# A change to a kernel

A Trainium2 kernel in raw Bass. Each change is traced through the code before it is run; then its result is given, and at the end why.

## The inputs

From the reference program:

~~~python
D_MODEL = 1024
BATCH = 1
SEQ = 512
DEPTH = 2
DEC_BATCH = 1
DEC_SEQ = 32
PAST_LEN = 1024
CHUNK = 64
Q_BLOCK = 128
N_MEM = 256
EPS = 1e-6
NEG_BIG = -1e30
EXP_CLIP = 80.0
FOX_HEADS = 8
FOX_DIM = 64
FOX_BIAS_INIT = 2.0
MLA_HEADS = 4
MLA_Q_RANK = 384
MLA_KV_RANK = 256
MLA_NOPE = 128
MLA_ROPE = 64
MLA_V = 128
ROPE_THETA = 10000.0
HG_HEADS = 4
HG_DK = 128
HG_DV = 128
X_HEADS = 4
X_DIM = 128
D_FF = 4 * D_MODEL
N_BRANCH = 3
BRANCH_W = 512
IN_SIZES = (FOX_HEADS * FOX_DIM, FOX_HEADS * FOX_DIM, FOX_HEADS * FOX_DIM, FOX_HEADS,
            MLA_Q_RANK, MLA_KV_RANK, MLA_ROPE,
            HG_HEADS * HG_DK, HG_HEADS * HG_DK, HG_HEADS * HG_DV, HG_HEADS * HG_DV,
            D_MODEL, D_MODEL, D_MODEL)
D_IN = sum(IN_SIZES)
kernel_name = 'hybrid_streaming_encoder_step'
~~~

The reference program's inputs, by name, type and shape:

~~~text
x_prompt: float32 [1, 512, 1024]
x_sample: float32 [1, 32, 1024]
cache_fox_k: float32 [2, 1, 1024, 8, 64]
cache_fox_v: float32 [2, 1, 1024, 8, 64]
cache_fox_logf: float32 [2, 1, 1024, 8]
cache_mla_ckv: float32 [2, 1, 1024, 256]
cache_mla_kpe: float32 [2, 1, 1024, 64]
state_hgrn: float32 [2, 1, 4, 128, 128]
cache_mem_k: float32 [2, 1, 256, 4, 128]
cache_mem_v: float32 [2, 1, 256, 4, 128]
mem_prompt: float32 [1, 256, 1024]
w_in: float32 [2, 1024, 7368]
b_fox: float32 [2, 8]
g_mla_q: float32 [2, 384]
w_mla_uq: float32 [2, 384, 768]
g_mla_kv: float32 [2, 256]
w_mla_ukv: float32 [2, 256, 1024]
g_hgrn_out: float32 [2, 128]
lb_hgrn: float32 [2, 512]
w_branch: float32 [2, 3, 512, 1024]
w_out: float32 [2, 1024, 1024]
w_xq: float32 [2, 1024, 512]
w_mem_k: float32 [2, 1024, 512]
w_mem_v: float32 [2, 1024, 512]
w_xo: float32 [2, 512, 1024]
w_up: float32 [2, 1024, 4096]
w_down: float32 [2, 4096, 1024]
g_norm: float32 [2, 6, 1024]
~~~

## The kernel

This version passes the check below. Parts that the changes do not touch are left out, as marked.

~~~python
from contextlib import ExitStack
import numpy as np
import concourse.bass as bass
from concourse import mybir
F32 = mybir.dt.float32
F32R = mybir.dt.float32r
U8 = mybir.dt.uint8
ALU = mybir.AluOpType
ACT = mybir.ActivationFunctionType
AX = mybir.AxisListType
P = 128
D_MODEL, SEQ, DEPTH, DEC_SEQ, PAST_LEN = 1024, 512, 2, 32, 1024
CHUNK, N_MEM, EPS, NEG_BIG, EXP_CLIP = 64, 256, 1e-6, -1e30, 80.0
FOX_HEADS, FOX_DIM = 8, 64
MLA_HEADS, MLA_Q_RANK, MLA_KV_RANK, MLA_NOPE, MLA_ROPE, MLA_V = 4, 384, 256, 128, 64, 128
ROPE_THETA = 10000.0
HG_HEADS, HG_DIM = 4, 128
X_HEADS, X_DIM = 4, 128
D_FF = 4 * D_MODEL
NT = SEQ + DEC_SEQ
HALF = NT // 2
TB = SEQ // P
KT = D_MODEL // P
MT = MLA_KV_RANK // P
QT = MLA_Q_RANK // P
# ... lines 26 to 32 stand in the diff
C_CKV = C_CQ + MLA_Q_RANK
C_KPE = C_CKV + MLA_KV_RANK
C_HQ = C_KPE + MLA_ROPE
C_HF, C_HI, C_HG = C_HQ + 512, C_HQ + 1024, C_HQ + 1536
C_GATE = C_HQ + 2048
K_ID, K_ONES, K_CAUSAL, K_CHUNK, K_SAMPLE, K_ROT = 0, 128, 256, 384, 512, 544
K_COS, K_SIN, K_RESET, K_SEL = 672, 672 + NT, 672 + 2 * NT, 672 + 3 * NT
K_HEAD = K_SEL + 256
K_END = K_HEAD + FOX_HEADS
V_NORM, V_CQ, V_CKV, V_HG, V_LB, V_ROWS = 0, 48, 51, 53, 54, 62
LEVELS = [64, 32, 16, 8, 4, 2, 1]
NL = len(LEVELS) + 1
LOW_ROWS = 32
BIG, SMALL = 2.0 ** 60, 2.0 ** -60
assert PAST_LEN % CHUNK == 0 and DEC_SEQ <= CHUNK
class Turns:
    def __init__(self):
        self.fills, self.uses, self.of, self.layer = {}, {}, {}, None
    def add(self, bank, name, parts=1):
        name = (self.layer, name)
        assert name not in self.of, name
# ... lines 54 to 60 stand in the diff
    "kpe": (1, 0), "qpe": (1, 1), "rot": (1, 2), ("mla", -1): (1, 3), ("mla", 1): (1, 4), ("mlas", "S"): (1, 5),
    ("mlas", "PV"): (1, 6), ("mla", "feat"): (1, 7),
    "hi": (2, 0), "hi 2": (2, 1), "kd": (2, 6), "hg": (2, 7)}
HG_GATE, HG_GATE_AT = 2, (4, 6)
def memory_name(i):
    return ("memk", "memv")[i // 4], i % 4
def weight_slots():
    s = []
    def w_in(col, n, name):
        s.extend(("w_in", 0, KT, col + P * i, P, [(name, i)]) for i in range(n))
    def gates(b):
        w_in_gate = C_GATE + D_MODEL * b
        s.extend(("w_in", 0, KT, w_in_gate + P * m, P, [("gate", b, m)]) for m in range(KT))
    def branch(b):
        for j in range(KT // 2):
            s.append((f"w_branch{b}", 0, 4, 256 * j, 256, [("br", b, 2 * j), ("br", b, 2 * j + 1)]))
            for i in MEMORY_AT.get((b, j), ()):
                memory(i)
    def memory(i):
        kind = ("memk", "memv")[i // 4]
        s.append(("w_mem_" + kind[3], 0, KT, P * (i % 4), P, [(kind, i % 4)]))
    w_in(C_FQ, 4, "fq"), w_in(C_FK, 4, "fk"), w_in(C_FF, 1, "ff"), w_in(C_FV, 4, "fv")
    gates(0), branch(0)
# ... lines 84 to 88 left out
    for n in range(KT):
        s.append(("w_out", 0, KT, P * n, P, [("out", n)]))
        for i in MEMORY_AT.get(("out", n), ()):
# ... lines 92 to 98 left out
SLOTS = weight_slots()
SLOT_OF = {name: n for n, s in enumerate(SLOTS) for name in s[5]}
N_SLOTS = len(SLOTS)
THIRDS = {("fq", 2): "TO", ("xq", 2): "TO", ("up", 0, 2): "TO",
# ... lines 103 to 112 left out
END_BANKS = ("T", "O", "A0", "A1")
def prompt_units(heads):
    return [(qb, h) for qb in range(TB) for h in range(heads)]
def plan_layer(t, count, layer):
    t.layer = layer
    def gemm(*names):
        for n in names:
            if n in THIRDS:
                t.add(THIRDS[n][0], (n, 0)), t.add(THIRDS[n][1], (n, 1))
                continue
            t.add(f"G{count['g'] % 2}", n)
            count["g"] += 1
    def tr(name):
        t.add("TO"[count["t"] % 2], name)
        count["t"] += 1
    def stat(k):
        t.add("A0", ("stat", k, 0)), t.add("A1", ("stat", k, 1))
    def tokens(kind):
        for tb in range(TB + 1):
            tr((kind, "tok", tb))
# ... lines 133 to 135 left out
    def attention(kind, heads):
        n = TB * heads
        gate((kind, -1))
        for i in range(n + 3):
            if i < n:
                t.add(SCORE_BANKS[i % 3], (kind, "S", i))
            if 2 <= i <= n + 1:
                gemm((kind, "PT", i - 2))
            if i >= 3 and (i - 3) % heads == 0:
                t.add("O", (kind, "O", (i - 3) // heads), heads)
            if i in PREPARED[kind]:
                gemm(PREPARED[kind][i])
            gate((kind, i))
    def sample(kind, banks=("A0", "A1", "T"), batches=3):
        for b in banks:
            t.add(b, (kind, "S", b))
        gate((kind, "S"))
        for j in range(batches):
            tr((kind, "PT", j))
        t.add("A0", (kind, "PV"))
        gate((kind, "PV"))
    def to_features(kind):
        for f in range(4):
            tr((kind, "feat", f))
        gate((kind, "feat"))
    def branch(b, memory=False):
        for j in range(KT // 2):
# ... lines 163 to 169 stand in the diff
    gemm(*[("fq", n) for n in range(4)], *[("fk", n) for n in range(4)], ("ff", 0), *[("fv", n) for n in range(4)])
# ... lines 171 to 178 stand in the diff
            t.add(b, (("foxs", g), "S", b))
        gate((("foxs", g), "S"))
        if g == 0:
            gemm(*[("foxs", 1, "KT", j) for j in range(4)])
        for j in range(3):
            tr((("foxs", g), "PT", j))
        t.add("A0", (("foxs", g), "PV"))
        gate((("foxs", g), "PV"))
    to_features("fox")
    branch(0)
    gemm(*[("cq", n) for n in range(QT)])
    gemm(("ckv", 0))
    stat(1)
    gemm(*[("ckv", n) for n in range(1, MT)], ("kpe", 0))
    gate("kpe")
    stat(2)
    t.add("A0", ("rot", 0, 0)), t.add("A1", ("rot", 0, 1))
    gemm(*[("qn", h) for h in range(4)], ("qpe", 0), ("qpe", 1))
    gate("qpe")
    for j in (1, 2):
        t.add("A0", ("rot", j, 0)), t.add("A1", ("rot", j, 1))
    gate("rot")
    tokens("ckv")
# ... lines 202 to 207 left out
    t.add("A1", ("mlas", "o"))
# ... lines 209 to 212 left out
    tokens("hi")
    for h in range(HG_HEADS + 1):
        for lv in range(NL):
            if h < HG_HEADS:
                gemm(("hgA", h, lv))
            if h and lv == HG_STEP_U:
                t.add("A0", ("hg", "U", h - 1)), t.add("A1", ("hg", "Us", h - 1))
            if h and lv == HG_STEP_O:
                tr(("hg", "O", h - 1)), tr(("hg", "Os", h - 1))
            if h < HG_HEADS and lv in HG_GATE_AT:
                a = HG_GATE_AT.index(lv)
                t.add(("A0", "A1")[a], (("gate", 2, HG_GATE + h), a))
        if h < HG_HEADS:
            tr(("hg", "kdT", h)), tr(("hg", "kdTs", h))
# ... lines 227 to 231 left out
    for n in range(KT):
        gemm(("out", n), *[memory_name(i) for i in MEMORY_AT.get(("out", n), ())])
    for kind in ("memk", "memv"):
        for b in range(MB):
            tr((kind, "tok", b))
# ... lines 237 to 245 left out
    for g in range(MLP_GROUPS):
        gemm(*[("up", g, n) for n in range(KT)])
        if g == MLP_GROUPS - 1 and layer + 1 < DEPTH:
            tr(("vec",))
        gemm(*[("down", g, n) for n in range(KT)])
    stat(7)
def plan_program():
# ... lines 253 to 255 left out
    for j in range(2 * (TB + 1)):
        t.add(END_BANKS[j % 4], ("x", j))
    t.add("T", ("vec",))
# ... lines 259 to 261 left out
    for j in range(2 * (TB + 1)):
        t.add(END_BANKS[j % 4], ("y", j))
    return t
def hybrid_encoder(nc, A, O):
    with ExitStack() as ctx:
# ... lines 267 to 281 left out
        raw = sb("w_raw", [P, RAW, KT * P])
        w_hi, w_lo = sb("w_hi", [P, SPLIT, KT * P], F32R), sb("w_lo", [P, SPLIT, KT * P], F32R)
        cst = sb("constants", [P, K_END])
# ... lines 285 to 297 left out
        M = alternatives(
            4 * RW,
            [("U", [P, KT, NT], F32)],
            [("fk_s", [DEC_SEQ, 512], F32), ("fo_tok", [P, TB, 512], F32), ("ncums", [FOX_HEADS, CACHED], F32),
             ("ncum_parts", [P, SEQ], F32R)])
        m_area = sb("m_area", [P, RW])
        R = alternatives(
# ... lines 305 to 308 left out
            [("fvT", [P, 4, NT], F32)],
# ... lines 310 to 322 left out
        S = alternatives(
            None,
            [("x_tok", [P, TB, D_MODEL], F32), ("xs_tok", [DEC_SEQ, D_MODEL], F32), ("mask32", [P, NL, P], F32)],
            [("fq", [P, FOX_HEADS, NT], F32), ("fk", [P, 4, NT], F32), ("fv_tok", [P, TB, 512], F32),
             ("fv_s", [DEC_SEQ, 512], F32), ("fk_tok", [P, TB, 512], F32),
             ("foS", [P, 4, DEC_SEQ], F32), ("fq_new", [P, FOX_HEADS, DEC_SEQ], F32),
             ("flogT", [FOX_HEADS, NT], F32), ("flogf", [P, TB + 1, FOX_HEADS], F32), ("clogf", [P, CB, FOX_HEADS], F32)],
            [("ckv", [P, MT, NT], F32), ("wukv", [P, MT, 1024], F32),
             ("qn", [P, 4, NT], F32), ("qpe", [P, 2, NT], F32), ("kn", [P, 4, SEQ], F32),
# ... lines 332 to 361 left out
        ident, ones = cst[:, K_ID:K_ID + P], cst[:, K_ONES:K_ONES + P]
        COS, SIN = cst[:, K_COS:K_COS + NT], cst[:, K_SIN:K_SIN + NT]
        SEL = cst[0:FOX_HEADS, K_SEL:K_SEL + 256]
# ... lines 365 to 367 left out
        raw_arrived = [sem(f"raw_arrived_{r}") for r in range(RAW)]
        high_split, weights_split = sem("high_split"), sem("weights_split")
        vector_chain, scalar_chain = sem("vector_chain"), sem("scalar_chain")
# ... lines 371 to 390 left out
        ident_loaded, consts_loaded = sem("ident_loaded"), sem("consts_loaded")
# ... lines 392 to 413 left out
        def emptied(eng, name, l=None):
            bank, _, uses, _ = turn(name, l)
            eng.wait_ge(EMPTIED[bank], uses + 1)
# ... lines 417 to 431 left out
        def pieces(name):
            if name in THIRDS:
                return [((name, a), bank_of((name, a))[:, 0:HALF], slice(a * HALF, (a + 1) * HALF)) for a in range(2)]
            return [(name, g_tile(name), slice(0, NT))]
# ... lines 436 to 458 left out
        def source(l, matrix, row, kt, col, cols):
            if matrix.startswith("w_branch"):
                w = A["w_branch"][l:l + 1, int(matrix[-1])]
            else:
                w = A["w_in" if matrix == "kpe" else matrix][l:l + 1]
            w = w.rearrange("a r c -> (a r) c")
            return w[row:row + P * kt, col:col + cols].rearrange("(k p) c -> p k c", p=P)
        def load_slot(sp, l, s):
            matrix, row, kt, col, cols, _ = SLOTS[s]
            at = N_SLOTS * l + s
            r = at % RAW
            if at >= RAW:
                sp.wait_ge(weights_split, at - RAW + 1)
            dst = raw[:, r, :].rearrange("p (k c) -> p k c", k=kt)
            src = source(l, matrix, row, kt, col, cols)
            if matrix == "kpe":
                sp.dma_start(dst[:, :, 0:MLA_ROPE], src).then_inc(raw_arrived[r], 16)
                sp.dma_start(dst[:, :, MLA_ROPE:P], src).then_inc(raw_arrived[r], 16)
            else:
                sp.dma_start(dst, src).then_inc(raw_arrived[r], 16)
        def raw_value(at):
            twice = [N_SLOTS * l + SLOT_OF["kpe", 0] for l in range(DEPTH)]
            return 16 * (at // RAW + 1) + 16 * sum(k <= at and k % RAW == at % RAW for k in twice)
        def load(eng, dst, src, key):
            eng.dma_start(dst, src).then_inc(DMA[key], 16)
        def layer_of(name, l):
            return A[name][l:l + 1]
        def sp_vectors(sp, l):
            v = layer_of("g_norm", l).rearrange("a g (t p) -> (a g t) p", p=P)
            load(sp, vecs[V_NORM:V_CQ, :], v, "vecs")
            load(sp, vecs[V_CQ:V_CKV, :], layer_of("g_mla_q", l).rearrange("a (t p) -> (a t) p", p=P), "vecs")
            load(sp, vecs[V_CKV:V_HG, :], layer_of("g_mla_kv", l).rearrange("a (t p) -> (a t) p", p=P), "vecs")
            load(sp, vecs[V_HG:V_LB, :], layer_of("g_hgrn_out", l), "vecs")
            load(sp, vecs[V_LB:V_ROWS, :], A["lb_hgrn"].rearrange("l (t p) -> (l t) p", p=P), "vecs")
        def sp_columns(sp, l):
            load(sp, bfox[:, :], layer_of("b_fox", l).rearrange("a h -> h a"), "columns")
            load(sp, lbsel[:, :], A["lb_select"][l:l + 1].rearrange("a p d -> (a p) d"), "columns")
# ... lines 496 to 502 stand in the diff
                        sp.wait_ge(x_ready, since(x_ready, 0))
                    else:
                        for j in range(2 * (TB + 1) - 4, 2 * (TB + 1)):
                            emptied(sp, ("x", j), l="in")
                    sp.dma_start(x_kept, x[:, :, :]).then_inc(DMA["x_out"], 16)
                if s == SLOT_OF["out", 4]:
                    emptied(sp, ("br", 2, KT - 1)), emptied(sp, ("br", 2, KT - 2))
                    sp.wait_ge(DMA["x_out"], since(DMA["x_out"], 16))
                    sp.dma_start(x[:, :, :], x_kept).then_inc(DMA["x_back"], 16)
                if l + 1 < DEPTH and s == SLOT_OF["up", 1, 0]:
                    sp_vectors(sp, l + 1), sp_columns(sp, l + 1)
        def split_slot(pool, l, s):
            at = N_SLOTS * l + s
            pool.wait_ge(raw_arrived[at % RAW], raw_value(at))
            if at >= SPLIT:
                filled(pool, last_piece(SLOTS[s - SPLIT][5][-1]), l=l - (s < SPLIT))
            nc.gpsimd.tensor_copy(w_hi[:, at % SPLIT, :], raw[:, at % RAW, :]).then_inc(high_split, 1)
            pool.wait_ge(high_split, at + 1)
            nc.gpsimd.tensor_tensor(w_lo[:, at % SPLIT, :], raw[:, at % RAW, :],
                                    w_hi[:, at % SPLIT, :].bitcast(F32), ALU.subtract).then_inc(weights_split, 1)
        def level_view(tile, lv):
            w = 2 * LEVELS[lv]
            return tile[:, 0:SEQ if w > DEC_SEQ else NT].rearrange("p (b w) -> p b w", w=w)
# ... lines 526 to 544 left out
        def pool_layer(pool, l):
            for s in range(N_SLOTS):
# ... lines 547 to 550 left out
        def slot_weights(pe, name):
            s = SLOT_OF[name]
            at = N_SLOTS * layer_now[0] + s
# ... lines 554 to 557 left out
            return [w[:, at % SPLIT, :].rearrange("p (k c) -> p k c", k=kt)[:, :, c:c + P] for w in (w_hi, w_lo)]
# ... lines 559 to 588 left out
        def norm_products(pe, k, names, hi, lo, base):
# ... lines 590 to 593 left out
            for t in range(KT):
                pe.wait_ge(h_lo_ready, since(h_lo_ready, base + t + 1))
                for name, G, (whi, wlo) in zip(names, banks, split):
                    for a in range(2):
                        c = slice(a * HALF, (a + 1) * HALF)
# ... lines 599 to 608 left out
        def half_product(pe, name, a, hi, lo):
            whi, wlo = slot_weights(pe, name)
            dst = bank_free(pe, (name, a))[:, 0:HALF]
            c = slice(a * HALF, (a + 1) * HALF)
# ... lines 613 to 638 left out
        def tokens(pe, kind, tiles):
            for tb in range(TB + 1):
                c0, c1 = (P * tb, P * tb + P) if tb < TB else (SEQ, NT)
                bank = bank_free(pe, (kind, "tok", tb))
                at = 0
                for tile in tiles:
                    rows = tile.shape[0]
                    last = pe.transpose(bank[0:c1 - c0, at:at + rows], tile[:, c0:c1], ident[0:rows, 0:rows])
                    at += rows
                last.then_inc(fill_sem((kind, "tok", tb)), 1)
# ... lines 649 to 654 left out
                    scores(pe, qb, h, dst).then_inc(fill_sem((kind, "S", i)), 1)
# ... lines 656 to 691 left out
        def memory_transposes(pe, j):
            if j == 0:
                pe.wait_ge(DMA["mem"], since(DMA["mem"], 16))
            transposes(pe, ("memT", j), [(S["mem_tok"][:, b, P * (2 * j + f):P * (2 * j + f) + P], 256 * f + P * b)
                                         for f in range(2) for b in range(MB)])
        def memory_products(pe, at):
            for i in MEMORY_AT.get(at, ()):
                if i == 0:
                    emptied(pe, ("memT", 3)), emptied(pe, ("memT", 2))
# ... lines 701 to 708 left out
                    for i in range(4):
                        memory_transposes(pe, i)
                memory_products(pe, (b, n // 2))
        def fox_cached_v(g):
            return R["fVc"] if g == 0 else S["fk_tok"][:, :, :].rearrange("p a (b c) -> p (a b) c", b=2)
        def chunks(name_banks):
            return list(zip(name_banks, (0, 512, 1024), (512, 1024, CACHED)))
        def pe_fox(pe):
            fq, fk = S["fq"], S["fk"]
            norm_products(pe, 0, (("fq", 0), ("fq", 1)), r_hi, r_lo, XG0)
            third_product(pe, ("fq", 2), r_hi, r_lo)
            gemm(pe, ("fq", 3), r_hi, r_lo)
            for n in range(4):
                gemm(pe, ("fk", n), r_hi, r_lo)
            gemm(pe, ("ff", 0), h_hi, h_lo, wait_h=H0)
            for n in range(4):
                gemm(pe, ("fv", n), h_hi, h_lo)
            emptied(pe, ("fk", 3))
            tokens(pe, "fk", [fk[:, n, :] for n in range(4)])
            pe.wait_ge(ff_vector, since(ff_vector, 2))
            for tb in range(TB + 1):
                c0, c1 = (P * tb, P * tb + P) if tb < TB else (SEQ, NT)
# ... lines 731 to 736 stand in the diff
                bank = bank_free(pe, name)
                for b in range(4):
# ... lines 739 to 746 stand in the diff
            def scores(pe, qb, h, dst):
                n = dst.shape[1]
                pe.matmul(dst, head_rows[:, h:h + 1].to_broadcast([P, P]), M["ncum_parts"][:, 0:n],
                          start=True, stop=True)
                return pe.matmul(dst, fq[:, h, P * qb:P * qb + P], fk[:, h // 2, 0:n],
                                 start=False, stop=True, skip_group_check=True)
            def cached_keys(name):
                _, g, _, j = name
                f, half = j // 2, j % 2
                if j == 0:
                    pe.wait_ge(DMA["foxc"], since(DMA["foxc"], 32 + 32 * g))
                transposes(pe, name, [(R["fKc"][:, 4 * half + b, P * f:P * f + P], P * b) for b in range(4)])
            attention(pe, "fox", scores, lambda b, h: S["fv_tok"][:, b, 64 * h:64 * h + 64], FOX_DIM, cached_keys)
            for g in range(2):
                kind = ("foxs", g)
                for j in (2, 3):
                    emptied(pe, ("foxs", g, "KT", j))
                for bank, c0, c1 in chunks(("A0", "A1", "T")):
                    dst = bank_free(pe, (kind, "S", bank))
                    pe.matmul(dst[:, 0:c1 - c0], SEL[:, P * g:P * g + P], M["ncums"][:, c0:c1],
                              start=True, stop=True)
                    for f in range(2):
                        k = R["fKT"][:, f, c0:c1] if c0 < PAST_LEN else fk[:, 2 * g + f, SEQ:NT]
                        q = S["fq_new"][:, :, :].rearrange("p h n -> p (h n)")
# ... lines 771 to 773 left out
                    last.then_inc(fill_sem((kind, "S", bank)), 1)
# ... lines 775 to 781 left out
                for f in range(2):
# ... lines 783 to 787 left out
                    last = pe.matmul(out, S["fv_s"][:, c:c + P], PTs[0:DEC_SEQ, CB, 64 * f:64 * f + 64],
# ... lines 789 to 793 left out
        def rot(pe, j, tile):
            for a in range(2):
                name = ("rot", j, a)
                pe.matmul(bank_free(pe, name)[:, 0:HALF], cst[:, K_ROT:K_ROT + P], tile[:, a * HALF:(a + 1) * HALF],
                          start=True, stop=True).then_inc(fill_sem(name), 1)
        def pe_mla(pe):
# ... lines 800 to 831 left out
            tokens(pe, "ckv", [ckv[:, 0, :], ckv[:, 1, :], kpe[0:MLA_ROPE, :]])
            pe.wait_ge(DMA["wukv"], since(DMA["wukv"], 16))
            for h in range(4):
                G = bank_free(pe, ("kn", h))
                for c in range(MT):
                    last = pe.matmul(G[:, 0, :], wukv[:, c, 256 * h:256 * h + P], ckv[:, c, 0:SEQ],
# ... lines 838 to 853 left out
            def latent(name):
# ... lines 855 to 864 left out
                else:
                    emptied(pe, ("mlas", "wukT", 0)), emptied(pe, ("mlas", "wukT", 1))
                    dst = one_bank(bank_free(pe, name))
                    for c in range(MT):
                        for h in range(4):
                            last = pe.matmul(dst[:, P * c + 32 * h:P * c + 32 * h + 32],
                                             R["wukT"][:, h, P * c:P * c + P], qn[:, h, SEQ:NT], start=True, stop=True)
# ... lines 872 to 874 left out
            for bank, c0, c1 in chunks(("A0", "A1", "T")):
                dst = bank_free(pe, ("mlas", "S", bank))
                old = c0 < PAST_LEN
                for c in range(MT):
                    k = R["ckvT"][:, c, c0:c1] if old else ckv[:, c, SEQ:NT]
                    pe.matmul(dst[:, 0:c1 - c0], R["qabs"][:, c, :], k, start=c == 0, stop=c == MT - 1)
                for j in range(4):
                    r = 64 * (j % 2)
                    k = R["kpeT"][r:r + 64, c0:c1] if old else kpe[r:r + 64, SEQ:NT]
                    last = pe.matmul(dst[32 * j:32 * j + 32, 0:c1 - c0], qpe[r:r + 64, j // 2, SEQ:NT], k,
# ... lines 885 to 906 left out
        def pe_hgrn(pe):
# ... lines 908 to 913 left out
            tokens(pe, "hi", [R["hviT"][:, n, :] for n in range(4)])
            emptied(pe, ("hi", "tok", TB)), emptied(pe, ("hi", "tok", TB - 1))
            def products(h, lv):
# ... lines 917 to 928 left out
                if diagonal or LEVELS[lv] < DEC_SEQ:
                    last = pe.matmul(G[0:DEC_SEQ, 1, 0:DEC_SEQ], k[:, SEQ:NT], q[:, SEQ:NT], start=True, stop=True)
# ... lines 931 to 941 left out
            def outputs(h):
# ... lines 943 to 958 left out
                pe.matmul(dst[0:DEC_SEQ, 0:P], R["hqd"][:, SEQ:NT], R["hS0"][:, h, :], start=False, stop=True) \
                    .then_inc(fill_sem(("hg", "Os", h)), 1)
            for h in range(HG_HEADS + 1):
# ... lines 962 to 970 left out
                if h < HG_HEADS:
# ... lines 972 to 974 left out
                    transposes(pe, ("hg", "kdTs", h), [(kd[:, SEQ:NT], 0)])
# ... lines 976 to 987 left out
        def pe_layer(pe):
# ... lines 989 to 1016 left out
            for j in range(4):
                last = pe.matmul(dst[32 * j:32 * j + 32, 0:N_MEM], xq[:, j, SEQ:NT], S["xsKT"][:, j, :],
# ... lines 1019 to 1043 left out
        def act_code():
# ... lines 1045 to 1111 left out
                            scale=SCALE[kind], accum_out=rsum[:, i:i + 1]).then_inc(empty_sem((kind, "S", i)), 1)
# ... lines 1113 to 1149 left out
            def o_high(act, kind):
                copy(r_hi[:, 0:4, SEQ:NT], O_S[kind][:, :, :]).then_inc(o_hi_ready, 1)
                for f in range(4):
                    name = (kind, "feat", f)
                    filled(act, name)
                    copy(r_hi[:, f, 0:SEQ], bank_of(name)).then_inc(o_hi_ready, 1)
            def memory_high(act, j):
                name = ("memT", j)
# ... lines 1158 to 1167 left out
            def memory_keep(act, at):
                for i in MEMORY_AT.get(at, ()):
# ... lines 1170 to 1195 left out
            def act_fox(act, l):
# ... lines 1197 to 1206 left out
                for m in range(4):
                    evacuate(act, ("fv", m), both(R["fvT"][:, m, :]))
# ... lines 1209 to 1212 left out
                emptied(act, ("fv", "tok", TB)), emptied(act, ("fv", "tok", TB - 1))
                store(act, "fox_v", l, S["fv_tok"][:, :, :], S["fv_s"][:, :], "v_out")
# ... lines 1215 to 1274 left out
            def act_hgrn(act, l):
# ... lines 1276 to 1340 left out
                for h in range(HG_HEADS):
                    for lv, half in enumerate(LEVELS):
                        i = h * len(LEVELS) + lv
                        n_tok = SEQ if 2 * half > DEC_SEQ else NT
# ... lines 1345 to 1358 left out
                        if lv == 5:
# ... lines 1360 to 1362 left out
                            lcp = hf[:, h, 0:SEQ].rearrange("p (b w) -> p b w", w=P)
# ... lines 1364 to 1379 left out
                load(act, S["mem_tok"][:, :, :], A["mem_prompt"][0].rearrange("(b p) c -> p b c", p=P), "mem")
# ... lines 1381 to 1438 left out
        def dve_code():
            n = [3]
            V = nc.vector
            def step(v, ins):
                n[0] += 1
                ins.then_inc(vector_chain, 1)
                v.wait_ge(vector_chain, n[0])
            def square_add(v, k, tiles, t):
                v.wait_ge(square_ready, since(square_ready, SQ0[k] + t + 1))
                first = tiles[:, 0, :] if t == 1 else acc
                ins = V.tensor_tensor(acc, first, tiles[:, t, :], ALU.add)
                if t < NORMS[k] - 1:
                    step(v, ins)
# ... lines 1452 to 1464 left out
            def post(v, k, gcol, tmp, *then):
                v.wait_ge(rs_ready, since(rs_ready, k + 1))
                for t in range(KT + 2):
# ... lines 1468 to 1471 left out
                    if 1 <= t <= KT:
                        v.wait_ge(vector_chain, n[0] - 1 if t < KT else n[0])
                        V.tensor_tensor(x[:, t - 1, :], x[:, t - 1, :], tmp[:, t - 1, :], ALU.add).then_inc(x_ready, 1)
                    if t >= 2 and then:
                        x_low(v, t - 2, *then)
            def to_tokens(v, kind, prompt, sample, cols):
                for tb in range(TB + 1):
                    name = (kind, "tok", tb)
                    filled(v, name)
                    dst = prompt[:, tb, 0:cols] if tb < TB else sample[:, 0:cols]
                    V.tensor_copy(dst, bank_of(name)[0:dst.shape[0], 0:cols]).then_inc(empty_sem(name), 1)
            def attention(v, kind, mask, dv):
                heads = HEADS[kind]
                units = prompt_units(heads)
                def outputs(qb):
# ... lines 1487 to 1491 left out
                    step(v, V.reciprocal(inv, rsum[:, qb * heads:(qb + 1) * heads]))
# ... lines 1493 to 1496 left out
                for i, (qb, h) in enumerate(units):
# ... lines 1498 to 1500 left out
                    if mask is not None:
                        diag = bank[:, nk - P:nk]
                        step(v, V.tensor_tensor(diag, diag, mask, ALU.add))
                    ins = V.tensor_reduce(negmax[:, i:i + 1], bank[:, 0:nk], AX.X, ALU.max, negate=True)
                    if SCALE[kind] != 1.0:
                        step(v, ins)
# ... lines 1507 to 1512 left out
            def sample(v, kind, n_keys, masked):
# ... lines 1514 to 1516 left out
                if masked:
                    new = SCORES[:, PAST_LEN:CACHED]
                    step(v, V.tensor_tensor(new, new, cst[:, K_SAMPLE:K_SAMPLE + DEC_SEQ], ALU.add))
                ins = V.tensor_reduce(negmax[:, 63:64], SCORES[:, 0:n_keys], AX.X, ALU.max, negate=True)
                if SCALE[kind] != 1.0:
                    step(v, ins)
# ... lines 1523 to 1526 left out
                step(v, V.tensor_reduce(rinv[:, 62:63], rsum[:, 60:60 + len(banks)], AX.X, ALU.add))
                step(v, V.reciprocal(rinv[:, 63:64], rinv[:, 62:63]))
                Ps = SBUF_P[kind][0]
                V.tensor_scalar_mul(Ps[:, 0:n_keys], Ps[:, 0:n_keys], rinv[:, 63:64]).then_inc(sample_probs, 1)
            def o_low(v, kind):
                v.wait_ge(o_hi_ready, since(o_hi_ready, OHI[kind] + 1))
                step(v, V.tensor_tensor(r_lo[:, 0:4, SEQ:NT], O_S[kind][:, :, :], r_hi[:, 0:4, SEQ:NT].bitcast(F32),
                                        ALU.subtract))
                for f in range(4):
                    name = (kind, "feat", f)
                    v.wait_ge(o_hi_ready, since(o_hi_ready, OHI[kind] + f + 2))
                    V.tensor_tensor(r_lo[:, f, 0:SEQ], bank_of(name), r_hi[:, f, 0:SEQ].bitcast(F32), ALU.subtract) \
                        .then_inc(empty_sem(name), 1)
            def memory_low(v, j):
                name = ("memT", j)
# ... lines 1542 to 1554 left out
            def merge(v, b):
                for m in range(KT):
# ... lines 1557 to 1561 left out
                    else:
                        step(v, V.tensor_tensor(both(g), g_tile(name), both(g), ALU.mult))
                        V.tensor_tensor(U[:, m, :], U[:, m, :], g, ALU.add).then_inc(empty_sem(name), 1)
# ... lines 1565 to 1574 left out
            def queries(v, m):
                for part, _, _ in pieces(("fq", m)):
                    filled(v, part)
                for part, src, c in pieces(("fq", m)):
                    for j in range(2):
                        r = slice(64 * j, 64 * j + 64)
                        ins = V.scalar_tensor_tensor(like(S["fq"][r, 2 * m + j, c], src), src[r], FOX_DIM ** -0.5,
# ... lines 1582 to 1597 left out
                        V.scalar_tensor_tensor(U[:, t, :], x[:, t, :], gT(V_NORM + t, V_NORM + t + 1), rs,
                                               ALU.mult, ALU.mult).then_inc(h32_ready, 1)
                    if t:
                        low(v, t - 1, H0, U)
            def lower_bound(v):
                v.wait_ge(DMA["columns"], since(DMA["columns"], 32))
                l0, l1 = gT(V_LB, V_LB + 4), gT(V_LB + 4, V_LB + 8)
                step(v, V.tensor_tensor(small[:, 16:20], l0, l1, ALU.max))
                step(v, V.tensor_tensor(small[:, 0:4], l0, small[:, 16:20], ALU.subtract))
                V.tensor_tensor(small[:, 4:8], l1, small[:, 16:20], ALU.subtract).then_inc(hz_vector, 1)
                v.wait_ge(hz_scalar, since(hz_scalar, 1))
                step(v, V.tensor_tensor(small[:, 16:20], small[:, 8:12], small[:, 12:16], ALU.add))
                step(v, V.reciprocal(small[:, 20:24], small[:, 16:20]))
                step(v, V.tensor_tensor(small[:, 8:12], small[:, 8:12], small[:, 20:24], ALU.mult))
                step(v, V.tensor_tensor(small[:, 12:16], small[:, 12:16], small[:, 20:24], ALU.mult))
                step(v, V.tensor_scalar(small[:, 16:20], small[:, 8:12], lbsel[:, 0:1], None, ALU.mult))
                step(v, V.scalar_tensor_tensor(small[:, 24:28], small[:, 12:16], lbsel[:, 1:2], small[:, 16:20],
                                               ALU.mult, ALU.add))
                step(v, V.tensor_scalar(small[:, 28:32], small[:, 24:28], -1.0, 1.0, ALU.mult, ALU.add))
            def dve_fox(v):
                e0, e1, flog = eg[0:FOX_HEADS, 0, :], eg[0:FOX_HEADS, 1, :], S["flogT"][:, :]
                step(v, V.memset(M["ncum_parts"][:, :].bitcast(F32), 0.0))
                emptied(v, ("ff", 0))
# ... lines 1621 to 1626 stand in the diff
                    name = ("flogf", tb)
                    filled(v, name)
                    V.tensor_copy(S["flogf"][0:rows, tb, :], bank_of(name)[0:rows, 0:FOX_HEADS]) \
                        .then_inc(empty_sem(name), 1)
                v.wait_ge(ff_vector, since(ff_vector, 2))
                step(v, V.memset(e0, 1.0))
                parts, ncums = M["ncum_parts"], M["ncums"]
                step(v, V.tensor_tensor_scan(e1[:, 0:SEQ], e0[:, 0:SEQ], flog[:, 0:SEQ], 0.0, ALU.mult, ALU.subtract))
                high = parts[0:FOX_HEADS, :]
# ... lines 1636 to 1641 stand in the diff
                    init = 0.0 if j == 0 else ncums[:, 511:512]
                    V.tensor_tensor_scan(ncums[:, 512 * j:512 * j + 512], e0[:, 0:512], bank_of(name)[0:FOX_HEADS, :],
                                         init, ALU.mult, ALU.subtract).then_inc(empty_sem(name), 1)
# ... lines 1645 to 1656 stand in the diff
                for g in range(2):
                    sample(v, ("foxs", g), CACHED, True)
                    gate(v, (("foxs", g), "S")), gate(v, (("foxs", g), "PV"))
                o_low(v, "fox")
                gate(v, ("fox", "feat"))
                merge(v, 0)
            def rope(v, j, tile):
                t = eg[:, 0, :]
                for a in range(2):
                    name = ("rot", j, a)
                    c = slice(a * HALF, (a + 1) * HALF)
                    filled(v, name)
                    V.tensor_tensor(t[:, c], bank_of(name)[:, 0:HALF], SIN[:, c], ALU.mult).then_inc(empty_sem(name), 1)
                    emptied(v, name)
                step(v, V.tensor_tensor(tile, tile, COS, ALU.mult))
                V.tensor_tensor(tile, tile, t, ALU.add).then_inc(rope_ready, 1)
                v.wait_ge(rope_ready, since(rope_ready, j + 1))
            def dve_mla(v):
                cq, ckv = S["cq"], S["ckv"]
                for k, nt, tile, col in ((1, QT, cq, V_CQ), (2, MT, ckv, V_CKV)):
                    square_sum(v, k, S["msq"])
                    if k == 2:
                        gate(v, "kpe")
                    v.wait_ge(rs_ready, since(rs_ready, k + 1))
                    for t in range(nt):
                        ins = V.scalar_tensor_tensor(tile[:, t, :], tile[:, t, :], gT(col + t, col + t + 1), rs,
# ... lines 1683 to 1685 left out
                        else:
                            step(v, ins)
# ... lines 1688 to 1692 left out
                to_tokens(v, "ckv", S["mo_tok"], S["ckv_s"], 320)
                gate(v, ("mla", -1))
                attention(v, "mla", cst[:, K_CHUNK:K_CHUNK + P], MLA_V)
# ... lines 1696 to 1700 left out
            def dve_hgrn(v):
                hq, hf, hk, hg, hE = S["hq"], S["hf"], S["hk"], S["hg"], S["hE"]
                ta, tb_, tc, td, te = eg[:, 0, :], eg[:, 1, :], acc, rs, hE[:, 0, :]
                for h in range(HG_HEADS):
                    z = hf[:, h, :]
                    emptied(v, ("hf", h))
                    step(v, V.scalar_tensor_tensor(ta, z, -1.0, z, ALU.mult, ALU.max))
# ... lines 1708 to 1710 left out
                    step(v, V.tensor_scalar(tc, tc, lb, 1.0, ALU.mult, ALU.add))
                    step(v, V.tensor_scalar(td, tc, SMALL, 1.0, ALU.mult, ALU.max))
                    step(v, V.tensor_scalar_min(tc, tc, BIG))
                    V.scalar_tensor_tensor(te, z, 0.0, tb_, ALU.max, ALU.add).then_inc(hz_vector, 1)
# ... lines 1715 to 1717 left out
                    step(v, V.tensor_scalar(hk[:, h, :], hk[:, h, :], one_less, None, ALU.mult))
                    step(v, V.scalar_tensor_tensor(z, z, 0.0, tb_, ALU.min, ALU.subtract))
                    step(v, V.tensor_tensor(z, z, tc, ALU.add))
                    step(v, V.tensor_tensor(z, z, td, ALU.add))
                    V.tensor_tensor_scan(te, cst[:, K_RESET:K_RESET + NT], z, 0.0, ALU.mult, ALU.add) \
                        .then_inc(hz_vector, 1)
                    v.wait_ge(hz_vector, since(hz_vector, 4 + 3 * h))
                    step(v, V.tensor_copy(z, te))
# ... lines 1726 to 1755 left out
                def decay_differences(h):
# ... lines 1757 to 1759 left out
                    ends = lc[:, 0:SEQ].rearrange("p (b w) -> p b w", w=P)
                    V.tensor_tensor(kd[:, 0:SEQ].rearrange("p (b w) -> p b w", w=P), ends,
                                    ends[:, :, P - 1:P].to_broadcast([P, TB, P]), ALU.subtract)
                    V.tensor_scalar(kd[:, SEQ:NT], lc[:, SEQ:NT], lc[:, NT - 1:NT], None, ALU.subtract) \
# ... lines 1764 to 1768 left out
                def states(h):
# ... lines 1770 to 1772 left out
                    step(v, V.tensor_copy(ST[:, 0, :], bank[:, 0:P]))
                    for tb in range(1, TB - 1):
                        step(v, V.scalar_tensor_tensor(ST[:, tb, :], ST[:, tb - 1, :], small[:, 16 + tb:17 + tb],
                                                       bank[:, P * tb:P * tb + P], ALU.mult, ALU.add))
                    V.scalar_tensor_tensor(R["hSf"][:, h, :], ST[:, TB - 2, :], small[:, 15 + TB:16 + TB],
                                           bank[:, P * (TB - 1):P * TB], ALU.mult, ALU.add) \
                        .then_inc(empty_sem(name), 1)
                def new_state(h):
# ... lines 1781 to 1783 left out
                    V.scalar_tensor_tensor(R["hS0"][:, h, :], R["hS0"][:, h, :], small[:, 16 + TB:17 + TB],
                                           bank_of(name)[:, 0:P], ALU.mult, ALU.add).then_inc(empty_sem(name), 1)
                hg_difference(V, 0), hg_difference(V, 1)
                gate(v, "hi"), gate(v, "hi 2")
                to_tokens(v, "hi", S["hv"], S["hv_s"], 512)
# ... lines 1789 to 1851 left out
            def dve_mlp(v):
                v.wait_ge(DMA["out"], since(DMA["out"], 32))
                v.wait_ge(rs_ready, since(rs_ready, 7))
                for g in range(MLP_GROUPS):
# ... lines 1856 to 1872 left out
                    for m in range(KT):
# ... lines 1874 to 1877 left out
                        else:
                            emptied(v, ("down", g - 1, m))
                            V.tensor_tensor(both(U[:, m, :]), both(U[:, m, :]), g_tile(name), ALU.add) \
# ... lines 1881 to 1883 left out
                square_add(v, 7, S["sqx"], KT - 1)
                if layer_now[0] + 1 < DEPTH:
                    post(v, 7, V_NORM + 5 * KT, S["sqx"], H_PARTS + XG0, V_NORM, r_hi, r_lo, layer_now[0] + 1)
                else:
                    post(v, 7, V_NORM + 5 * KT, S["sqx"])
            def layer(v):
                v.wait_ge(rs_ready, since(rs_ready, 1))
                queries(v, 0), queries(v, 1)
                h_parts(v)
                keys_scaled(v, 2), keys_scaled(v, 3)
                lower_bound(v)
                dve_fox(v)
                dve_mla(v)
                dve_hgrn(v)
                dve_cross(v)
                dve_mlp(v)
            return layer, vectors, x_low
        def x_pieces():
            return [(tb, c) for tb in range(TB + 1) for c in range(2)]
        def block_tokens(tb):
            return (P * tb, P * tb + P) if tb < TB else (SEQ, NT)
        block = ctx.enter_context(nc.Block())
        @block.sync
# ... lines 1907 to 1913 stand in the diff
            sp.dma_start(S["mask32"][:, :, :], A["level_masks"]).then_inc(consts_loaded, 16)
            for l in range(DEPTH):
                layer_now[0] = l
                sp_layer(sp, l)
            layer_now[0] = "out"
            for tb in range(TB + 1):
                for c in range(2):
                    emptied(sp, ("y", (TB + 1) * c + tb))
                if tb < TB:
                    sp.dma_start(O["y_prompt"][0, P * tb:P * tb + P], R["y_tok"][:, tb, :]).then_inc(y_out, 16)
                else:
                    sp.dma_start(O["y_sample"][0], R["ys_tok"][:, :]).then_inc(y_out, 16)
            sp.wait_ge(y_out, 16 * (TB + 1))
        @block.gpsimd
        def _(pool):
            pool.wait_ge(zero_set, 1)
            for l in range(DEPTH):
                layer_now[0] = l
                pool_layer(pool, l)
        @block.tensor
        def _(pe):
            layer_now[0] = "in"
            pe.wait_ge(ident_loaded, 16)
            for j, (tb, c) in enumerate(x_pieces()):
                if c == 0:
                    pe.wait_ge(x_arrived[tb], 16)
                tok = S["x_tok"][:, tb, :] if tb < TB else S["xs_tok"][:, :]
                rows = tok.shape[0]
                bank = bank_free(pe, ("x", j))
                for f in range(4):
                    last = pe.transpose(bank[:, rows * f:rows * f + rows], tok[:, P * (4 * c + f):P * (4 * c + f) + P],
                                        ident[0:rows, 0:rows])
                last.then_inc(fill_sem(("x", j)), 1)
            vector_transposes(pe, 0)
            for l in range(DEPTH):
                layer_now[0] = l
                pe_layer(pe)
            for c in range(2):
                layer_now[0] = DEPTH - 1
                pe.wait_ge(x_ready, since(x_ready, 2 * KT + 4 * c + 4))
                layer_now[0] = "out"
                for tb in range(TB + 1):
                    c0, c1 = block_tokens(tb)
                    name = ("y", (TB + 1) * c + tb)
                    bank = bank_free(pe, name)
                    for f in range(4):
                        last = pe.transpose(bank[0:c1 - c0, P * f:P * f + P], x[:, 4 * c + f, c0:c1], ident)
# ... lines 1961 to 1966 stand in the diff
            act.dma_start(S["xs_tok"][:, :], A["x_sample"][0]).then_inc(x_arrived[TB], 16)
            layer_now[0] = "in"
            for j in range(2 * (TB + 1)):
                emptied(act, ("x", j))
            layer = act_code()
            for l in range(DEPTH):
                layer_now[0] = l
                layer(act, l)
            layer_now[0] = "out"
            for c in range(2):
                for tb in range(TB + 1):
                    name = ("y", (TB + 1) * c + tb)
                    filled(act, name)
                    dst = R["y_tok"][:, tb, 512 * c:512 * c + 512] if tb < TB else R["ys_tok"][:, 512 * c:512 * c + 512]
                    nc.scalar.copy(dst, bank_of(name)[0:dst.shape[0], :]).then_inc(empty_sem(name), 1)
        @block.vector
        def _(v):
            nc.vector.memset(eps[:, :], EPS).then_inc(vector_chain, 1)
            nc.vector.memset(zero[:, :], 0.0).then_inc(zero_set, 1)
            layer_now[0] = "in"
            for j, (tb, c) in enumerate(x_pieces()):
                filled(v, ("x", j))
                c0, c1 = block_tokens(tb)
# ... lines 1990 to 1999 left out
            nc.vector.tensor_copy(head_rows[:, :], cst[:, K_HEAD:K_HEAD + FOX_HEADS]).then_inc(vector_chain, 1)
# ... lines 2001 to 2007 left out
_OUTS = {
    "y_prompt": (1, SEQ, D_MODEL), "y_sample": (1, DEC_SEQ, D_MODEL),
    "p_fox_k": (DEPTH, 1, SEQ, FOX_HEADS, FOX_DIM), "p_fox_v": (DEPTH, 1, SEQ, FOX_HEADS, FOX_DIM),
    "p_fox_logf": (DEPTH, 1, SEQ, FOX_HEADS), "p_mla_ckv": (DEPTH, 1, SEQ, MLA_KV_RANK),
    "p_mla_kpe": (DEPTH, 1, SEQ, MLA_ROPE), "p_hgrn_state": (DEPTH, 1, HG_HEADS, HG_DIM, HG_DIM),
# ... lines 2013 to 2017 left out
def shape_constants():
# ... lines 2019 to 2022 left out
    c[:, K_CAUSAL:K_CAUSAL + P] = np.where(i[:, None] >= i[None, :], 0.0, NEG_BIG)
# ... lines 2024 to 2033 left out
    pos = np.concatenate([np.arange(SEQ), PAST_LEN + np.arange(DEC_SEQ)]).astype(np.float32)
# ... lines 2035 to 2051 left out
    return {"constants": c, "level_masks": masks, "lb_select": select}
def kernel(**inputs):
# ... lines 2054 to 2058 left out
    arrays, A, O = {}, {}, {}
    given = {n: _np.ascontiguousarray(inputs[n]) for n in _INS}
    given.update(shape_constants())
    for name, a in given.items():
        arrays[f"in_{name}"] = a
        A[name] = nc.dram_tensor(f"in_{name}", a.shape, _mybir.dt.from_np(a.dtype), kind="ExternalInput").ap()
    for name, shape in _OUTS.items():
        O[name] = nc.dram_tensor(f"out_{name}", shape, _mybir.dt.float32, kind="ExternalOutput").ap()
    hybrid_encoder(nc, A, O)
    r = _run(nc, [arrays], core_ids=[0])
    return tuple(r.results[0][f"out_{name}"] for name in _OUTS)
~~~

## The check

Each version is built for the chip and then run in the instruction-level simulator with its race detector on. The run must end, and the outputs must be finite and agree with the reference within bounds. A version can fail by a data race, a semaphore race, a deadlock, NaN or inf, wrong values, a read of memory that it has not written, or a refusal by the build. The simulator fills memory that was never written with NaN and refuses most reads of bytes that still belong to an earlier tile.

## Change 1, to the kernel above

~~~diff
--- before.py
+++ after.py
@@ -26,7 +26,7 @@
 MB = N_MEM // P
 CB = PAST_LEN // P
 CACHED = PAST_LEN + DEC_SEQ
-RAW, SPLIT = 4, 2
+RAW, SPLIT = 2, 3
 MLP_GROUPS = D_FF // D_MODEL
 C_FQ, C_FK, C_FV, C_FF = 0, 512, 1024, 1536
 C_CQ = C_FF + FOX_HEADS
@@ -54,7 +54,7 @@
         fills, uses = self.fills.get(bank, 0), self.uses.get(bank, 0)
         self.fills[bank], self.uses[bank] = fills + parts, uses + 1
         self.of[name] = (bank, fills, uses, parts)
-MEMORY_AT = {(2, 3): (0,), **{("out", n): (n + 1,) for n in range(6)}, ("out", 7): (7,)}
+MEMORY_AT = {(2, 3): (0,), **{("out", n): (n + 1,) for n in range(5)}, ("out", 7): (6, 7)}
 GATES = {
     ("fox", -1): (0, 0), ("fox", 1): (0, 1), ("fox", 3): (0, 2), (("foxs", 0), "S"): (0, 3), (("foxs", 0), "PV"): (0, 4),
     (("foxs", 1), "S"): (0, 5), (("foxs", 1), "PV"): (0, 6), ("fox", "feat"): (0, 7),
@@ -163,7 +163,7 @@
             gemm(("br", b, 2 * j), ("br", b, 2 * j + 1))
             if memory and j == 2:
                 for i in range(4):
-                    tr(("memT", i))
+                    t.add(END_BANKS[i], ("memT", i))
             for i in MEMORY_AT.get((b, j), ()):
                 gemm(memory_name(i))
     stat(0)
@@ -171,8 +171,8 @@
     tokens("fk")
     for tb in range(TB + 1):
         tr(("flogf", tb))
+    tokens("fv")
     tr(("clogf", 0)), tr(("clogf", 1))
-    tokens("fv")
     attention("fox", FOX_HEADS)
     for g in range(2):
         for b in ("A0", "A1", "T"):
@@ -496,7 +496,7 @@
             clog = layer_of("cache_fox_logf", l)[:, 0].rearrange("a s h -> (a s) h")
             load(sp, S["clogf"][:, :, :], clog.rearrange("(b p) h -> p b h", p=P), "clogf")
         def sp_layer(sp, l):
-            for s in range(0 if l else SPLIT, N_SLOTS):
+            for s in range(0 if l else 2, N_SLOTS):
                 load_slot(sp, l, s)
                 if s == SLOT_OF["fk", 0]:
                     if l:
@@ -731,6 +731,8 @@
                 name = ("flogf", tb)
                 pe.matmul(bank_free(pe, name)[0:c1 - c0, 0:FOX_HEADS], S["flogT"][:, c0:c1],
                           ident[0:FOX_HEADS, 0:FOX_HEADS], start=True, stop=True).then_inc(fill_sem(name), 1)
+            emptied(pe, ("fv", 3))
+            tokens(pe, "fv", [R["fvT"][:, n, :] for n in range(4)])
             pe.wait_ge(DMA["clogf"], since(DMA["clogf"], 16))
             for j in range(2):
                 name = ("clogf", j)
@@ -739,8 +741,6 @@
                     last = pe.matmul(bank[0:FOX_HEADS, P * b:P * b + P], S["clogf"][:, 4 * j + b, :], ident,
                                      start=True, stop=True)
                 last.then_inc(fill_sem(name), 1)
-            emptied(pe, ("fv", 3))
-            tokens(pe, "fv", [R["fvT"][:, n, :] for n in range(4)])
             gate_product(pe, ("fox", -1))
             pe.wait_ge(ncum_ready, since(ncum_ready, 1))
             emptied(pe, ("fv", "tok", TB))
@@ -1621,6 +1621,11 @@
                 V.scalar_tensor_tensor(e0, flog, -1.0, flog, ALU.mult, ALU.max).then_inc(ff_vector, 1)
                 v.wait_ge(ff_scalar, since(ff_scalar, 1))
                 V.scalar_tensor_tensor(flog, flog, 0.0, e1, ALU.min, ALU.subtract).then_inc(ff_vector, 1)
+                for j in range(2):
+                    r = slice(64 - 64 * j, 128 - 64 * j)
+                    step(v, V.memset(S["fq"][r, :, :].rearrange("p (m t) n -> p m t n", t=2)[:, :, j, :], 0.0))
+                emptied(v, ("fq", 3)), emptied(v, (("fq", 2), 1))
+                step(v, V.tensor_copy(S["fq_new"][:, :, :], S["fq"][:, :, SEQ:NT]))
                 to_tokens(v, "fk", S["fk_tok"], M["fk_s"], 512)
                 for tb in range(TB + 1):
                     rows = P if tb < TB else DEC_SEQ
@@ -1636,6 +1641,7 @@
                 step(v, V.tensor_copy(high, e1[:, 0:SEQ]))
                 step(v, V.tensor_tensor(parts[LOW_ROWS:LOW_ROWS + FOX_HEADS, :], e1[:, 0:SEQ], high.bitcast(F32),
                                         ALU.subtract))
+                to_tokens(v, "fv", S["fv_tok"], S["fv_s"], 512)
                 for j in range(2):
                     name = ("clogf", j)
                     filled(v, name)
@@ -1645,12 +1651,6 @@
                     emptied(v, name)
                 V.tensor_tensor_scan(ncums[:, PAST_LEN:CACHED], e0[:, 0:DEC_SEQ], flog[:, SEQ:NT],
                                      ncums[:, PAST_LEN - 1:PAST_LEN], ALU.mult, ALU.subtract).then_inc(ncum_ready, 1)
-                for j in range(2):
-                    r = slice(64 - 64 * j, 128 - 64 * j)
-                    step(v, V.memset(S["fq"][r, :, :].rearrange("p (m t) n -> p m t n", t=2)[:, :, j, :], 0.0))
-                emptied(v, ("fq", 3)), emptied(v, (("fq", 2), 1))
-                step(v, V.tensor_copy(S["fq_new"][:, :, :], S["fq"][:, :, SEQ:NT]))
-                to_tokens(v, "fv", S["fv_tok"], S["fv_s"], 512)
                 v.wait_ge(DMA["x_out"], since(DMA["x_out"], 16))
                 gate(v, ("fox", -1))
                 attention(v, "fox", cst[:, K_CAUSAL:K_CAUSAL + P], FOX_DIM)
@@ -1907,7 +1907,6 @@
         def _(sp):
             layer_now[0] = 0
             sp_vectors(sp, 0)
-            sp.dma_start(cst[:, 0:K_CAUSAL], A["constants"][:, 0:K_CAUSAL]).then_inc(ident_loaded, 16)
             load_slot(sp, 0, 0), load_slot(sp, 0, 1)
             sp_columns(sp, 0)
             sp.dma_start(cst[:, K_CAUSAL:K_END], A["constants"][:, K_CAUSAL:K_END]).then_inc(consts_loaded, 16)
@@ -1961,6 +1960,7 @@
                     last.then_inc(fill_sem(name), 1)
         @block.scalar
         def _(act):
+            act.dma_start(cst[:, 0:K_CAUSAL], A["constants"][:, 0:K_CAUSAL]).then_inc(ident_loaded, 16)
             act.preload_act_table_set("natural_log_exp_and_others")
             for tb in range(TB):
                 act.dma_start(S["x_tok"][:, tb, :], A["x_prompt"][0, P * tb:P * tb + P]).then_inc(x_arrived[tb], 16)
~~~

### Trace

1. Hunks in order.
 - `RAW, SPLIT = 2, 3`: raw ring, `w_hi`/`w_lo` rings, `raw_arrived`, load and split waits.
 - `MEMORY_AT`: product 6 moves from `("out", 5)` to `("out", 7)`.
 - `memT` i goes to `END_BANKS[i]`: T, O, A0, A1 in place of alternating T/O.
 - The plan puts `tokens("fv")` before `clogf`; PE and DVE are reordered likewise.
 - `sp_layer` starts at literal 2.
 - The `fq` memsets and `fq_new` copy move before the `fk` tokens.
 - The `ident` DMA moves from SP to the ACT queue.

2. Space. `raw` falls from 4 to 2 slots of 4096 bytes (minus 8192). `w_hi` and `w_lo` each gain one slot (plus 8192 together). The net is zero.

3. Ring, first trips. SP loads slots 0 and 1 in the prologue, then starts at 2. Slot 2 waits `weights_split >= 1` and slot 3 waits for 2, so raw rows 0 and 1 have been split before reuse. `raw_value(2)` is 16*(1+1)=32 on `raw_arrived[0]`, two DMAs of 16. The `kpe` double load is counted by `k % RAW`. Splits 0 to 2 need no fill wait; split 3 waits for the last piece of slot 0. At layer 1, s=0 uses `SLOTS[-3]` with l-1, which is the slot three earlier. No row is overwritten while read.

4. Does less lookahead deadlock SP? Loading slot s needs split s-2, hence fill of s-5; before it was s-6. `sp_layer` has three side jobs. At `fk 0` (slot 4) the load needs only the split of slot 2. At `("out", 4)` the backwards list is mem5's predecessor order: mem4, out3, mem3, out2, mem2, so the load waits for mem2's fill. That product precedes `out 4` in PE order, and the following wait is for `br 2` slots already loaded. What empties the `out` banks is left out; only a dependence on `x_back` there could close a cycle, and the visible users of restored `x` are the `post` additions. At `("up", 1, 0)` the next-layer vectors are wanted only by `("vec",)` in the last MLP group. No cycle is visible.

5. Memory products. Tuples give 0; 1 to 5 after out 0 to 4; then (6, 7). All eight appear once. `weight_slots`, the plan, `memory_products` and `memory_keep` iterate the same dict, so slot order, G-bank turns and evacuations shift together.

6. `memT` banks. Four fewer `tr` calls leave the T/O parity unchanged. Each transpose group fills at most 256+128+128=512 columns, as the `x` fills do in these same four banks. A0/A1 last carry hgrn `U`/`Us`, and `bank_free` must see those emptied.

7. Is the PE wait on `memT` 3 and 2 still enough? They are now A1 and A0, so T and O (memT 0 and 1) are not named. `memory_low` empties on DVE; its body and call order are left out, but its index j suggests 0 to 3. The Trainium skill's PSUM page calls VectorE's queue strict FIFO, and an engine-attached increment fires on completion. Thus memT 3's increment follows the earlier low parts. The kernel's token wait `emptied(pe, ("fv", "tok", TB))` covers the other token bank by the same DVE order.

8. `fv` against `clogf`. The new T/O order on plan, PE and DVE is fk(5), flogf(5), fv(5), clogf(2). Total count stays the same, so later banks do not move. PE waits `emptied(("fv", 3))` before reading `fvT`; that is an ACT evacuation, needing no `clogf`. ACT's store waits for fv tokens TB and TB-1, one per bank. DVE reaches fv after the parts; PE needs only the emptied flogf banks. No circular wait appears.

9. `fq` moves. Could the new early wait for `fq` 3 and half 1 of `fq` 2 block? Half 1 sits in O, which the immediately following `fk` tokens need free anyway; `fq` 3's G bank must be free before the later G products. The memset rows complement the query rows. `fq` ends at 8*544=4352 words, over `x_tok` and `xs_tok`, whose PE reads DVE awaited through `filled(v, ("x", j))`; `mask32` starts at 5120. Each memset and the copy is a `step`, so the copy reads settled bytes. PE scores wait `ncum_ready`, now after all of this. `e0`/`e1` are untouched.

10. `ident`. ACT's first DMA increments `ident_loaded`; PE waits 16 before any transpose. The SP constant DMA covers other columns. A DMA on ACT is legal HWDGE.

11. The riskiest access is PE's read of memory parts after waiting only on A0 and A1, closed by `emptied(pe, ("memT", 3))` with DVE order. Second is SP's shorter lookahead. No printed line gives a failure; the forecast is a pass.

Verdict before the run: it passes the check (chance of passing: 85 in 100).

### Result

The version passed the check. It also gave the right result on a Trainium2 chip.

## Why change 1 passed

A near version failed with a data race:

~~~text
RaceCondition: Single-core race (core 0)
READ(fq) without proper synchronization with prior op WRITE(fq) which is DVE instruction #89, but this READ is only synchronized with DVE instructions through #88.
Prior Instruction I-24771 : DVE Memset out=[dt.float32@fq_set+278528:[[4352, 64], [1088, 4], [1, 544]]] mode=Const constant=0  update:S[vector_chain]++1
Current Instruction I-3322 :  PE Matmult out=[dt.float32@psum_set+2048:[[4096, 128], [1, 128]]] in=[dt.float32@fk_set:[[2176, 128], [1, 128]], dt.float32@fq_set:[[4352, 128], [1, 128]]] start_tensor_calc=False stop_tensor_calc=True tile_size=(128, 128) tile_position=(0, 0)  update:S[filled_A0]++1
~~~

From that version to this one:

~~~diff
--- before.py
+++ after.py
@@ -1622,4 +1622,9 @@
                 v.wait_ge(ff_scalar, since(ff_scalar, 1))
                 V.scalar_tensor_tensor(flog, flog, 0.0, e1, ALU.min, ALU.subtract).then_inc(ff_vector, 1)
+                for j in range(2):
+                    r = slice(64 - 64 * j, 128 - 64 * j)
+                    step(v, V.memset(S["fq"][r, :, :].rearrange("p (m t) n -> p m t n", t=2)[:, :, j, :], 0.0))
+                emptied(v, ("fq", 3)), emptied(v, (("fq", 2), 1))
+                step(v, V.tensor_copy(S["fq_new"][:, :, :], S["fq"][:, :, SEQ:NT]))
                 to_tokens(v, "fk", S["fk_tok"], M["fk_s"], 512)
                 for tb in range(TB + 1):
@@ -1647,9 +1652,4 @@
                 V.tensor_tensor_scan(ncums[:, PAST_LEN:CACHED], e0[:, 0:DEC_SEQ], flog[:, SEQ:NT],
                                      ncums[:, PAST_LEN - 1:PAST_LEN], ALU.mult, ALU.subtract).then_inc(ncum_ready, 1)
-                for j in range(2):
-                    r = slice(64 - 64 * j, 128 - 64 * j)
-                    step(v, V.memset(S["fq"][r, :, :].rearrange("p (m t) n -> p m t n", t=2)[:, :, j, :], 0.0))
-                emptied(v, ("fq", 3)), emptied(v, (("fq", 2), 1))
-                step(v, V.tensor_copy(S["fq_new"][:, :, :], S["fq"][:, :, SEQ:NT]))
                 v.wait_ge(DMA["x_out"], since(DMA["x_out"], 16))
                 gate(v, ("fox", -1))
~~~

The fragile place is `S["fq"]`. DVE zeroes the complementary half rows, and PE's fox scores then read whole 128-partition slices, `fq[:, h, P * qb:P * qb + P]`.

In the kernel before the change, the memsets came after the `ncum_ready` increment. What protected them was the `fv` `to_tokens` issued after them: PE's `emptied(pe, ("fv", "tok", TB))` could be met only once DVE was past them. Change 1 moves those tokens ahead of the `clogf` scans, so that wait no longer covers anything after the scans.

The near version left the memsets below the scan with `.then_inc(ncum_ready, 1)`. The message names memset #89 at `fq_set+278528`; 278528/4352 = 64, so this is the `j = 0` memset on partitions 64 to 127. The PE matmult reading `fq_set` is ordered only through #88, likely that scan, which the code issues immediately before.

This version puts both memsets and the `fq_new` copy before `to_tokens(v, "fk", ...)`, so `pe.wait_ge(ncum_ready, since(ncum_ready, 1))` follows them all. The deciding rule comes from the code and the message: a wait covers only what precedes its increment. The PSUM page adds that VectorE's queue is strict FIFO and that engine-attached increments fire on completion.

The trace in hindsight. Step 9 decided it: "PE scores wait `ncum_ready`, now after all of this" is the line that closes the race. Step 8 did not record that moving the `fv` tokens takes away the cover that `emptied(pe, ("fv", "tok", TB))` gave the memsets, and step 11 ranked the `memT` read as riskiest where the near run broke at `fq`.

Step 4 on `x_back`, step 6 on earlier A0/A1 use, and step 7 on `memory_low` rested partly on left-out lines. The pass settles those doubts for this version in the simulator, and the chip run gave the right result.

To carry over. When an evacuation whose `emptied` wait gates another engine is moved earlier, list every write on the same engine that used to precede it and check that each still precedes an increment the reader waits for.
